# A change to a kernel

A Trainium2 kernel in Tile. Each change is traced through the code before it is run; then its result is given, and at the end why.

## The inputs

From the reference program:

~~~python
D_MODEL = 1024
BATCH = 1
SEQ = 256
DEPTH = 2
CHUNK = 64
MEM_LEN = 256
Q_BLOCK = 128
N_MIXERS = 2
DA_HEADS = 6
DA_HEAD_DIM = 64
DA_WIDTH = DA_HEADS * 2 * DA_HEAD_DIM
HG_HEADS = 6
HG_KEY_DIM = 128
HG_VAL_DIM = 128
HG_KEY_WIDTH = HG_HEADS * HG_KEY_DIM
HG_VAL_WIDTH = HG_HEADS * HG_VAL_DIM
MEM_HEADS = 4
MEM_HEAD_DIM = 64
MEM_WIDTH = MEM_HEADS * MEM_HEAD_DIM
MIX_WIDTH = DA_WIDTH + MEM_WIDTH
D_FF_DENSE = 2816
N_EXPERTS = 8
TOP_K = 2
D_FF_EXPERT = 3584
EPS = 1e-6
MASK_VALUE = -1e30
N_A = (DEPTH + 1) // 2
N_B = DEPTH // 2
kernel_name = "hybrid_diffattn_hgrn2_moe_trunk"
F32 = jnp.float32
_drawn_inputs = setup_inputs
def setup_inputs(seed: int = 0) -> dict:
    key = jax.random.key(seed)
    ks = iter(jax.random.split(key, 40))
    D = D_MODEL
    res = (2.0 * DEPTH) ** -0.5
    def nrm(shape, scale):
        return jax.random.normal(next(ks), shape, F32) * scale
    def gain(shape):
        return 1.0 + 0.02 * jax.random.normal(next(ks), shape, F32)
    return {
        "x": nrm((BATCH, SEQ, D), 1.0),
        "mem": nrm((BATCH, MEM_LEN, D), 1.0),
        "a_norm_mix": gain((N_A, D)),
        "a_w_in": nrm((N_A, D, 3 * DA_WIDTH + MEM_WIDTH), D ** -0.5),
        "a_lam_q1": nrm((N_A, DA_HEAD_DIM), 0.1),
        "a_lam_k1": nrm((N_A, DA_HEAD_DIM), 0.1),
        "a_lam_q2": nrm((N_A, DA_HEAD_DIM), 0.1),
        "a_lam_k2": nrm((N_A, DA_HEAD_DIM), 0.1),
        "a_subln": gain((N_A, 2 * DA_HEAD_DIM)),
        "a_mem_norm": gain((N_A, D)),
        "a_w_mem_kv": nrm((N_A, D, 2 * MEM_WIDTH), D ** -0.5),
        "a_w_out": nrm((N_A, MIX_WIDTH, D), MIX_WIDTH ** -0.5 * res),
        "b_norm_mix": gain((N_B, D)),
        "b_w_in": nrm((N_B, D, 2 * HG_KEY_WIDTH + 2 * HG_VAL_WIDTH + MEM_WIDTH), D ** -0.5),
        "b_lb_logits": nrm((N_B, HG_KEY_WIDTH), 0.5),
        "b_out_norm": gain((N_B, HG_VAL_DIM)),
        "b_mem_norm": gain((N_B, D)),
        "b_w_mem_kv": nrm((N_B, D, 2 * MEM_WIDTH), D ** -0.5),
        "b_w_out": nrm((N_B, HG_VAL_WIDTH + MEM_WIDTH, D), (HG_VAL_WIDTH + MEM_WIDTH) ** -0.5 * res),
        "dense_norm": gain((N_A, D)),
        "dense_w_gate_up": nrm((N_A, D, 2 * D_FF_DENSE), D ** -0.5),
        "dense_w_down": nrm((N_A, D_FF_DENSE, D), D_FF_DENSE ** -0.5 * res),
        "moe_norm": gain((N_B, D)),
        "moe_router": nrm((N_B, D, N_EXPERTS), D ** -0.5),
        "moe_w_gate_up": nrm((N_B, N_EXPERTS, D, 2 * D_FF_EXPERT), D ** -0.5),
        "moe_w_down": nrm((N_B, N_EXPERTS, D_FF_EXPERT, D), D_FF_EXPERT ** -0.5 * res),
        "final_norm": gain((D,)),
    }
def setup_inputs(seed=0):
    import zlib
    import numpy as np
    out = dict(_drawn_inputs(seed))
    spreads = {}
    factors = {'a_lam_k1': 3.43,
     'a_lam_q2': 3.707,
     'a_subln': 7.065,
     'a_mem_norm': 8.0,
     'b_norm_mix': 4.832,
     'b_out_norm': 24.296,
     'b_mem_norm': 27.337,
     'dense_norm': 4.795,
     'moe_norm': 11.164,
     'final_norm': 7.884}
    for name, (base, spread) in spreads.items():
        noise = np.random.default_rng([zlib.crc32(name.encode()), seed]).standard_normal(out[name].shape)
        drawn = base * np.exp(spread * noise) if base else spread * noise
        out[name] = __import__('jax').numpy.asarray(drawn.astype(out[name].dtype))
    for name, factor in factors.items():
        out[name] = (out[name] * factor).astype(out[name].dtype)
    return out
~~~

## The kernel

This version passes the check below. Parts that the changes do not touch are left out, as marked.

~~~python
import math
from contextlib import ExitStack
import numpy as np
import concourse.bass as bass
import concourse.tile as tile
from concourse import mybir
from concourse._compat import with_exitstack
F32 = mybir.dt.float32
F32R = mybir.dt.float32r
I32 = mybir.dt.int32
AF = mybir.ActivationFunctionType
ALU = mybir.AluOpType
AX = mybir.AxisListType
P = 128
D = 1024
S = 256
M = 256
KB = D // P
NH = 6
DW = 768
MH = 4
MD = 64
FFD = 2816
NE = 8
FFE = 3584
NJ = FFE // 512
CAP = 128
EPS = 1e-6
LAM0 = 0.8 - 0.6 * float(np.exp(-0.3 * 0))
SLOPES = [float(np.float32(2.0 ** (-8.0 * (i + 1) / NH))) for i in range(NH)]
BIG = 1e32
TINY = 2.0 ** -63
TW = 2048
C_ID, C_UP, C_ONE, C_IOTA, C_END = 0, 128, 256, 384, 512
T_DIST, T_END = 0, 384
R_SUB, R_ON, R_LAM, R_END = 0, 128, 256, 512
G_A, G_AM, G_D, G_B, G_BM, G_COLS = range(6)
RAW, RAW2, HL = 3, 8, 3
SB = 4
NT = 10 + 4 + 4 + 33 + 13 + 4
def _consts():
    c = np.zeros((P, C_END), np.float32)
    i = np.arange(P)
    c[:, C_ID:C_ID + P] = np.eye(P)
    c[:, C_UP:C_UP + P] = i[:, None] < i[None, :]
    c[:, C_ONE:C_ONE + P] = 1.0
    c[:, C_IOTA:C_IOTA + P] = i[None, :]
    t = np.zeros((P, T_END), np.float32)
    k = np.arange(S)
    for off, q0, nk in ((0, 0, 128), (128, 128, 256)):
        q = q0 + i
        d = np.abs(q[:, None] - k[None, :nk]).astype(np.float32)
        t[:, off:off + nk] = np.where(k[None, :nk] // 64 <= q[:, None] // 64, d, BIG)
    u = np.zeros((P, 9, P), np.float32)
    msk = np.zeros((P, 7, 64), np.int32)
    for l in range(8):
        b = 1 << l
        for tl in range(1 + (l == 7)):
            for col in range(P):
                g = tl * P + col
                mid = g // (2 * b) * (2 * b) + b
                tau = tl * P + i
                if g >= mid:
                    u[:, l + tl, col] = (tau >= mid) & (tau <= g)
                else:
                    u[:, l + tl, col] = (tau > g) & (tau < mid)
        if l < 7:
            n = np.arange(64)
            msk[:, l] = (i[:, None] // (2 * b) == n[None, :] // b) & (i[:, None] % (2 * b) < b)
    return c, t, u.reshape(P, 9 * P), msk.reshape(P, 7 * 64)
def _kb(w, c0, n=256):
    return w[:, c0:c0 + n].reshape(KB, P, n).transpose(1, 0, 2)
def _stream(i):
    out = []
    def add(a):
        out.append(np.ascontiguousarray(a).reshape(P, TW))
    aw, bw = i["a_w_in"][0], i["b_w_in"][0]
    kv = [i["a_w_mem_kv"][0], i["b_w_mem_kv"][0]]
# ... lines 79 to 87 stand in the diff
    for t in range(4):
        add(_kb(i["a_w_out"][0], 256 * t))
    gu, dn = i["dense_w_gate_up"][0], i["dense_w_down"][0]
    for f in range(FFD // 256):
        add(_kb(gu, 256 * f))
        add(_kb(gu, FFD + 256 * f))
        if f > 0:
            add(dn[256 * (f - 1):256 * f].reshape(2, P, D).transpose(1, 0, 2))
    add(dn[FFD - 256:].reshape(2, P, D).transpose(1, 0, 2))
    for c0 in (768, 1024, 1280, 2304, 2560, 2816, 3072, 0, 256, 512, 1536, 1792, 2048):
        add(_kb(bw, c0))
    for t in range(4):
        add(_kb(i["b_w_out"][0], 256 * t))
    gu, dn = i["moe_w_gate_up"][0], i["moe_w_down"][0]
    units = [(e, j) for e in range(NE) for j in range(NJ)]
    def down(e, j):
        for h in range(2):
            add(dn[e, 512 * j:512 * j + 512, 512 * h:512 * h + 512].reshape(4, P, 512).transpose(1, 0, 2))
    for e, j in units:
        for base in (0, FFE):
            for h in range(2):
                add(gu[e, 512 * h:512 * h + 512, base + 512 * j:base + 512 * j + 512].reshape(4, P, 512).transpose(1, 0, 2))
        down(e, j)
    return np.stack(out)
class Weights:
    def __init__(self, nc, wts, pool, order, side=None):
        self.nc, self.wts, self.order, self.side = nc, wts, order, side
        self.pool, self.more = pool, None
        self.loads = self.splits = self.used = self.turn = 0
        self.raw, self.ready, self.late = [], [], []
        self.limit = self.fine = len(order)
    def load(self, parts=1):
        if self.loads >= len(self.order):
            return
        if self.more is None or self.turn % (RAW + RAW2) < RAW:
            raw = self.pool.tile([P, TW], F32, tag="raw", bufs=RAW, name="raw")
        else:
            raw = self.more.tile([P, TW], F32, tag="raw2", bufs=RAW2, name="raw2")
        self.turn += 1
        w = TW // parts
        self.raw.append(raw)
        src = self.wts[self.order[self.loads]]
        self.loads += 1
        return [lambda c=c: self.nc.sync.dma_start(raw[:, c:c + w], src[:, c:c + w]) for c in range(0, TW, w)]
    def cut(self, n):
        return 1 if n < self.fine else 2 if n < len(self.order) - 1 else 4
    def issue(self):
        for dma in self.load(self.cut(self.loads)) or ():
            dma()
    def pieces(self, parts):
        while self.loads <= self.splits:
            self.issue()
        raw = self.raw.pop(0)
        hi = self.pool.tile([P, TW], F32R, tag="hi", bufs=HL, name="hi")
        lo = self.pool.tile([P, TW], F32R, tag="lo", bufs=HL, name="lo")
        self.splits += 1
        self.ready.append((hi, lo))
        w = TW // parts
        def first(c):
            self.nc.scalar.activation(hi[:, c:c + w], raw[:, c:c + w], AF.Copy)
        def rest(c):
            self.nc.vector.tensor_tensor(out=lo[:, c:c + w], in0=raw[:, c:c + w], in1=hi[:, c:c + w].bitcast(F32), op=ALU.subtract)
# ... lines 150 to 152 left out
    def split(self, parts=1):
        if self.splits >= len(self.order):
            return
        for first, rest in self.pieces(parts):
            first()
            if self.side is not None and parts == 1:
                self.late.append(rest)
                self.side.after(3, self.catch_up)
            else:
                rest()
# ... lines 163 to 165 left out
    def next(self, held=0):
        while self.splits < min(self.used - held + HL, self.limit):
            self.split(self.cut(self.splits))
# ... lines 169 to 174 left out
        self.todo, self.n, self.at, self.base = [], 0, 0, 0
    def phase(self):
        self.base = self.at
    def add(self, pos, fn, *args):
        self.after(self.base + pos - self.at, fn, *args)
# ... lines 180 to 193 left out
def trunk(ctx, tc, xT_in, memT_in, wts, gcols, grows, rows, lbl, router, cst_in, tab_in, u_in, msk_in, out):
    nc = tc.nc
    V, A, T, G = nc.vector, nc.scalar, nc.tensor, nc.gpsimd
# ... lines 197 to 199 left out
    wp = ctx.enter_context(pool("wp", "left"))
# ... lines 201 to 205 left out
    def pb():
        return ps.tile([P, 512], F32, tag="b", bufs=2, name="pb")
    def pc():
        return ps.tile([P, 512], F32, tag="c", bufs=3, name="pc")
    side = Side()
    W = Weights(nc, wts, wp, list(range(NT + NE * NJ * 6)), side)
# ... lines 212 to 218 left out
    W.order[NT:] = moe_order
    def mm3(o, sh, sl, mh, ml, first, last):
        T.matmul(o, lhsT=sh, rhs=mh, start=first, stop=False)
        T.matmul(o, lhsT=sh, rhs=ml, start=False, stop=False)
        T.matmul(o, lhsT=sl, rhs=mh, start=False, stop=last)
    def split(hi, lo, src):
        A.activation(hi, src, AF.Copy)
        V.tensor_tensor(out=lo, in0=src, in1=hi.bitcast(F32), op=ALU.subtract)
    def v2(o):
        return o.rearrange("p (a b) -> p a b", a=2)
    def rstd_of(ss, n, width):
        m = main.tile([P, 4], F32, name="meansq", bufs=4)
        r = main.tile([P, 4], F32, name="rstd", bufs=8)
        V.tensor_scalar(m[:, :width], ss, 1.0 / n, EPS, op0=ALU.mult, op1=ALU.add)
        G.tensor_tensor(out=r[:, :width], in0=m[:, :width], in1=nhalf[:, :width], op=ALU.pow)
        return r
    def scaled_blocks(hi, lo, xT, gi, ks):
        for k in ks:
            gk = gc[:, gi * KB + k:gi * KB + k + 1]
            A.activation(hi[:, k], xT[:, k], AF.Copy, scale=gk)
            V.scalar_tensor_tensor(lo[:, k], xT[:, k], gk, hi[:, k].bitcast(F32), op0=ALU.mult, op1=ALU.subtract)
    class Norm:
        def __init__(self):
            self.sq = {}
        def square(self, xT, ks):
            n = ks[0] // 2
            self.sq[n] = t1.tile([P, 2, S], F32, name="sq", bufs=3)
            A.activation(self.sq[n], xT[:, ks[0]:ks[0] + 2], AF.Square)
        def sum(self, ks):
            n = ks[0] // 2
            if n:
                V.tensor_tensor(out=self.sq[n], in0=self.sq[n], in1=self.sq[n - 1], op=ALU.add)
        def reduce(self):
            self.o = pc()
            for h in range(2):
                for i in range(2):
                    T.matmul(self.o[:, i:i + 1], lhsT=self.sq[KB // 2 - 1][:, h, i * P:(i + 1) * P], rhs=one,
                             start=h == 0 and i == 0, stop=h == 1 and i == 1)
        def rsqrt(self):
            self.r = rstd_of(self.o[:, 0:2], D, 2)
        def diag(self):
            self.dg = t1.tile([P, 2, P], F32, name="dg")
            for i in range(2):
                V.tensor_scalar(self.dg[:, i], ident, self.r[:, i:i + 1], None, op0=ALU.mult)
        def spread(self):
            o = pc()
            T.matmul(o[:, :S], lhsT=cst[:, C_ONE:C_ONE + P], rhs=self.dg.rearrange("p a b -> p (a b)"), start=True, stop=True)
            self.row = t1.tile([P, S], F32, name="row", bufs=2)
            A.activation(self.row, o[:, :S], AF.Copy)
        def blocks(self, at, xT, ks):
            side.after(at, self.square, xT, ks)
            side.after(at + 2, self.sum, ks)
        def plan(self, at, diag=5, spread=7):
            for d, fn in ((0, self.reduce), (2, self.rsqrt), (diag, self.diag), (spread, self.spread)):
                side.after(at + d, fn)
    def hilo():
        return (main.tile([P, KB, S], F32R, tag="hh", name="hh"), main.tile([P, KB, S], F32R, tag="hl", name="hl"))
    ALLK = tuple(range(KB))
    def group(o, act, w, tok, b, ks, first, last):
        hh, hl = act
        wh, wl = w
        for n, k in enumerate(ks):
# ... lines 281 to 288 left out
    def taken(held=0):
        return tuple(t.rearrange("p (k n) -> p k n", k=KB) for t in W.next(held))
    def product(act, tok):
        w = taken()
        o = v2(pa())
        for b in range(2):
            group(o, act, w, tok, b, ALLK, True, True)
        return o
    def products_staged(act, tok, stages, n):
        ws = [taken(m) for m in range(n)]
        os = [v2(pa()) for _ in range(n)]
        for m, ks in enumerate(stages):
# ... lines 301 to 304 left out
    def times_row(dst, o, row):
        V.tensor_tensor(out=dst, in0=o, in1=row.unsqueeze(1).to_broadcast([P, 2, S]), op=ALU.mult)
    def times_col(dst, o, r):
        for i in range(2):
            A.activation(dst[:, i], o[:, i], AF.Copy, scale=r[:, i:i + 1])
    def transposed(hi, lo, m, k2):
        o = pc()
        for k in range(2):
            for i in range(2):
                c = (2 * k2 + k) * P
                T.transpose(out=o[:, k * S + i * P:k * S + i * P + P], in_=m[:, i, c:c + P], identity=ident)
        split(hi[:, 2 * k2:2 * k2 + 2].rearrange("p a b -> p (a b)"),
              lo[:, 2 * k2:2 * k2 + 2].rearrange("p a b -> p (a b)"), o)
    class Softmax:
# ... lines 319 to 326 left out
        def exps(self):
            self.r = self.pl.tile([P, 4], F32, name="sm", bufs=4)
            n = 0
            for src in self.srcs:
                for m in range(src.shape[1]):
                    A.activation(self.s[:, n], src[:, m], AF.Exp, bias=self.mx[:, n:n + 1], scale=self.scale,
                                 accum_out=self.r[:, n:n + 1])
# ... lines 334 to 336 left out
    class MemAttention(Softmax):
        def __init__(self, pl, nb, banks, i, mixed):
            self.pl, self.nb, self.banks, self.i, self.mixed, self.pT, self.om = pl, nb, banks, i, mixed, {}, {}
        def scores(self, qm, km):
            i = self.i
            self.o = [self.banks(), self.banks()]
            for h2 in range(2):
                for hh in range(2):
                    rs = slice(hh * MD, hh * MD + MD)
                    T.matmul(self.o[hh][:, h2 * M:(h2 + 1) * M], lhsT=qm[rs, h2, i * P:(i + 1) * P], rhs=km[rs, h2],
                             start=True, stop=True)
        def maximum(self):
            s = self.pl.tile([P, MH, M], F32, tag="s", bufs=self.nb, name="sm_s")
            self.maxima(self.pl, s, [v2(self.o[0]), v2(self.o[1])], MD ** -0.5)
        def turn(self, hh):
            pt = pc()
            for h2 in range(2):
                for m in range(2):
                    n = h2 * 2 + m
                    T.transpose(out=pt[:, n * P:(n + 1) * P], in_=self.s[:, hh * 2 + h2, m * P:(m + 1) * P], identity=ident)
            self.pT[hh] = self.pl.tile([P, 4, P], F32, name="pT", bufs=2)
            A.activation(self.pT[hh].rearrange("p a b -> p (a b)"), pt, AF.Copy)
        def values(self, hh, vm):
            om = pc()
            for h2 in range(2):
                h = h2 * 2 + hh
                for m in range(2):
                    T.matmul(om[:, h2 * MD:(h2 + 1) * MD], lhsT=self.pT[hh][:, h2 * 2 + m], rhs=vm[:, m, h * MD:(h + 1) * MD],
                             start=m == 0, stop=m == 1)
            self.om[hh] = om
        def scaled(self, hh):
            V.tensor_tensor(out=self.mixed[:, self.i, DW:].rearrange("p (h2 hh d) -> p h2 hh d", h2=2, hh=2)[:, :, hh],
                            in0=self.om[hh][:, :P].rearrange("p (h d) -> p h d", h=2),
                            in1=self.r[:, 2 * hh:2 * hh + 2].unsqueeze(2).to_broadcast([P, 2, MD]), op=ALU.mult)
        def plan(self, at, qm, km, vm):
            side.add(at, self.scores, qm, km)
            side.add(at + 2, self.maximum)
            side.add(at + 5, self.exps)
            side.add(at + 9, self.invert)
            for hh in range(2):
                side.add(at + 9 + 2 * hh, self.turn, hh)
                side.add(at + 12 + 2 * hh, self.values, hh, vm)
                side.add(at + 13 + 2 * hh, self.scaled, hh)
    t1s = ExitStack()
    t1 = t1s.enter_context(pool("t1", "right"))
    gc = keep.tile([P, G_COLS * KB], F32, name="gc")
    xT = main.tile([P, KB, S], F32, tag="xT", name="xT")
    cst = keep.tile([P, C_END], F32, name="cst")
    rw = t1.tile([P, R_END], F32, name="rw")
    ident = cst[:, C_ID:C_ID + P]
    nhalf = keep.tile([P, 4], F32, name="nhalf")
    V.memset(nhalf, -0.5)
    ready = keep.tile([P, 1], F32, name="ready")
    A.activation(ready, nhalf[:, 0:1], AF.Exp)
    one = keep.tile([P, 1], F32, name="one")
    V.memset(one, 1.0)
    memT = keep.tile([P, KB, S], F32, tag="x", name="memT")
    nc.sync.dma_start(gc, gcols)
    with pool("ta", "right") as ta:
        tab = ta.tile([P, T_END], F32, name="tab")
        for h, dma in enumerate(W.load(4)):
            nc.sync.dma_start(xT[:, 2 * h:2 * h + 2], xT_in[:, 2 * h:2 * h + 2])
            dma()
        for n in range(2):
            for dma in W.load(4):
                dma()
        nc.sync.dma_start(cst, cst_in)
        act = hilo()
        for q, (first, rest) in enumerate(W.pieces(4)):
# ... lines 406 to 424 stand in the diff
        qT = ta.tile([P, 6, S], F32, name="qT")
        kT = ta.tile([P, 6, S], F32, name="kT")
        vt = ta.tile([P, 2, DW], F32, name="vt")
        qm = ta.tile([P, 2, S], F32, name="qm")
        mixed = t1.tile([P, 2, D], F32, tag="mixed", name="mixed")
        def scalars():
            ljunk = ta.tile([P, 64], F32, name="ljunk")
            for n in range(2):
                a = rw[:, R_LAM + n * 128:R_LAM + n * 128 + 64]
                b = rw[:, R_LAM + n * 128 + 64:R_LAM + n * 128 + 128]
                V.scalar_tensor_tensor(ljunk, a, 1.0, b, op0=ALU.mult, op1=ALU.mult, accum_out=lam[:, n:n + 1])
            A.activation(lam[:, 0:2], lam[:, 0:2], AF.Exp)
            V.scalar_tensor_tensor(lam[:, 2:3], lam[:, 1:2], -LAM0, lam[:, 0:1], op0=ALU.add, op1=ALU.subtract)
            V.tensor_scalar(sub, rw[:, R_SUB:R_SUB + P], 1.0 - LAM0, None, op0=ALU.mult)
        def lower():
            V.tensor_tensor(out=lb[:, 0], in0=lg, in1=lg, op=ALU.subtract)
            A.activation(lb[:, 0], lb[:, 0], AF.Exp)
            V.reciprocal(out=lb[:, 1], in_=lb[:, 0])
            V.tensor_tensor(out=lb[:, 0], in0=lb[:, 0], in1=lb[:, 1], op=ALU.mult)
            V.tensor_tensor(out=lb[:, 1], in0=lb[:, 0], in1=lb[:, 0], op=ALU.subtract)
            V.tensor_scalar(lb[:, 2], lb[:, 1], -1.0, 1.0, op0=ALU.mult, op1=ALU.add)
        class DiffAttention(Softmax):
            def __init__(self, t, i):
                self.t, self.i, self.nk = t, i, P * (i + 1)
            def scores(self):
                t, i, nk = self.t, self.i, self.nk
                self.o = [pb(), pb()]
                for h in range(2):
                    c = slice(h * nk, h * nk + nk)
                    for m in range(2):
                        rs = slice(m * 64, m * 64 + 64)
                        T.matmul(self.o[m][:, c], lhsT=qT[rs, 2 * t + h, i * P:(i + 1) * P], rhs=kT[rs, 2 * t + h, :nk],
                                 start=True, stop=True)
            def biased(self):
                t, i, nk = self.t, self.i, self.nk
                tb = tab[:, 0:128] if i == 0 else tab[:, 128:384]
                s = ta.tile([P, 4, S], F32, tag="s", bufs=SB, name="s")[:, :, :nk]
                for h in range(2):
                    for m in range(2):
                        V.scalar_tensor_tensor(s[:, 2 * h + m], tb, -8.0 * SLOPES[2 * t + h],
                                               self.o[m][:, h * nk:h * nk + nk], op0=ALU.mult, op1=ALU.add)
                self.maxima(ta, s, [s], 0.125)
            def combine(self):
                s, r = self.s, self.r
                self.invert()
                rl = ta.tile([P, 4], F32, name="rl", bufs=2)
                V.tensor_scalar(rl, r, lam[:, 2:3], None, op0=ALU.mult)
                for h in range(2):
                    V.tensor_scalar(s[:, 2 * h + 1], s[:, 2 * h + 1], rl[:, 2 * h + 1:2 * h + 2], None, op0=ALU.mult)
                    V.scalar_tensor_tensor(s[:, 2 * h], s[:, 2 * h], r[:, 2 * h:2 * h + 1], s[:, 2 * h + 1],
                                           op0=ALU.mult, op1=ALU.add)
            def turn(self):
                i, nk = self.i, self.nk
                pt = pc()
                for h in range(2):
                    for k in range(i + 1):
                        n = h * (i + 1) + k
                        T.transpose(out=pt[:, n * P:(n + 1) * P], in_=self.s[:, 2 * h, k * P:(k + 1) * P], identity=ident)
                self.aT = ta.tile([P, 2 * i + 2, P], F32, name=f"aT{i}", bufs=3)
                A.activation(self.aT, pt[:, :2 * nk].rearrange("p (a b) -> p a b", a=2 * i + 2), AF.Copy)
            def values(self):
                t, i = self.t, self.i
                self.o = pc()
                for h in range(2):
                    c = (2 * t + h) * P
                    for k in range(i + 1):
                        T.matmul(self.o[:, h * P:(h + 1) * P], lhsT=self.aT[:, h * (i + 1) + k], rhs=vt[:, k, c:c + P],
                                 start=k == 0, stop=k == i)
                self.ss = ta.tile([P, 2], F32, name="ss2", bufs=3)
                junk = ta.tile([P, P], F32, name="junk")
                for h in range(2):
                    A.activation(junk, self.o[:, h * P:(h + 1) * P], AF.Square, accum_out=self.ss[:, h:h + 1])
            def rms(self):
                self.r2 = rstd_of(self.ss, P, 2)
            def norm(self):
                t, i = self.t, self.i
                for h in range(2):
                    V.scalar_tensor_tensor(mixed[:, i, (2 * t + h) * P:(2 * t + h + 1) * P], self.o[:, h * P:(h + 1) * P],
                                           self.r2[:, h:h + 1], sub, op0=ALU.mult, op1=ALU.mult)
            def plan(self, p, v):
                i = self.i
                for pos, fn in ((p, self.scores), (p + 2, self.biased), (p + 5 + 2 * i, self.exps),
                                (p + 9 + 3 * i, self.combine), (p + 12 + 4 * i, self.turn), (v, self.values),
                                (v + 3, self.rms), (v + 6, self.norm)):
                    side.add(pos, fn)
        ma = [None, None]
        kmv = [[kp.tile([P, 2, M], F32, name=f"{c}{n}") for c in ("km", "vm")] for n, kp in ((0, ta), (1, t1))]
        def mem_scaled(n, ks):
            if ma[n] is None:
# ... lines 514 to 531 stand in the diff
            times_row((qT, kT)[n % 2][:, n // 2 * 2:n // 2 * 2 + 2], os[n] if n < 3 else product(act, False), nx.row)
# ... lines 533 to 544 stand in the diff
    with pool("td", "right") as td:
        nd = Norm()
        act = (td.tile([P, KB, S], F32R, name="dh"), td.tile([P, KB, S], F32R, name="dl"))
        def residual(t, o):
            ks = (2 * t, 2 * t + 1)
            V.tensor_tensor(out=xT[:, ks[0]:ks[0] + 2], in0=o, in1=xT[:, ks[0]:ks[0] + 2], op=ALU.add)
            scaled_blocks(*act, xT, G_D, ks)
            nd.blocks(1, xT, ks)
        os = products_staged(oact, False, ((0, 1, 2, 3), (6, 7), (4, 5)), 1)
        for t in range(4):
            residual(t, os[t] if t < 1 else product(oact, False))
        side.phase()
        nd.plan(7, 4, 8)
        def ff(first=False):
            sg = td.tile([P, 2, S], F32, name="sg", bufs=2)
            if first:
                og, ou = products_staged(act, False, ((0, 1, 2, 3, 4, 5), (6, 7)), 2)
                times_row(sg, og, nd.row)
                A.activation(sg, sg, AF.Silu)
            else:
                times_row(sg, product(act, False), nd.row)
                side.after(2, A.activation, sg, sg, AF.Silu)
                ou = product(act, False)
            up = td.tile([P, 2, S], F32, name="up", bufs=2)
            times_row(up, ou, nd.row)
            V.tensor_tensor(out=up, in0=up, in1=sg, op=ALU.mult)
            ah = td.tile([P, 2, S], F32R, name="ah", bufs=2)
            al = td.tile([P, 2, S], F32R, name="al", bufs=2)
            split(ah, al, up)
            return ah, al
        def ff_down(n, a):
            wh, wl = (t.rearrange("p (f n) -> p f n", f=2) for t in W.next())
            last = n == FFD // 256 - 1
            for c in range(KB):
                for f in range(2):
                    mm3(acc[c // 2][:, c % 2 * S:(c % 2 + 1) * S], wh[:, f, c * P:(c + 1) * P], wl[:, f, c * P:(c + 1) * P],
                        a[0][:, f], a[1][:, f], n == 0 and f == 0 and c % 2 == 0, last and f == 1 and c % 2 == 1)
                side.tick()
                if last and c % 2:
                    settle(c // 2)
        act_b = hilo()
        nb = Norm()
        def settle(c):
            ks = (2 * c, 2 * c + 1)
            sl = xT[:, 2 * c:2 * c + 2]
            V.tensor_tensor(out=sl, in0=v2(acc[c]), in1=sl, op=ALU.add)
            scaled_blocks(*act_b, xT, G_B, ks)
            nb.blocks(8 - c, xT, ks)
        prev = ff(True)
        acc = [pb(), pb(), pc(), pc()]
        for n in range(1, FFD // 256):
            cur = ff()
            ff_down(n - 1, prev)
            prev = cur
        ff_down(FFD // 256 - 1, prev)
        act = act_b
        side.phase()
        nb.plan(14, 4, 8)
    with pool("th", "right") as th:
        uc = th.tile([P, 9, P], F32R, name="uc")
        G.dma_start(uc, u_in.rearrange("p (l t) -> p l t", l=9))
        msk = th.tile([P, 7, 64], I32, name="msk")
# ... lines 607 to 610 left out
        qm = th.tile([P, 2, S], F32, name="qm")
# ... lines 612 to 615 left out
        def forget(t, o):
            fz = th.tile([P, 2, S], F32, name="fz")
            times_row(fz, o, nb.row)
            sl = slice(2 * t, 2 * t + 2)
            def gates():
                A.activation(sig[:, sl], fz, AF.Sigmoid)
                A.activation(kT[:, sl], fz, AF.Sigmoid, scale=-1.0)
# ... lines 623 to 628 left out
        def output_gate(t, o):
            for i in range(2):
                A.activation(gs[:, i, 2 * t:2 * t + 2].rearrange("p h t -> p (h t)"), o[:, i], AF.Sigmoid,
# ... lines 632 to 641 left out
        def logs():
            for h in range(NH):
                A.activation(sig[:, h], sig[:, h], AF.Ln, bias=lb[:, 1, h:h + 1], scale=lb[:, 2, h:h + 1])
        def turn_logs(h2):
            o = pc()
# ... lines 647 to 650 left out
            split(fh[:, :, 2 * h2:2 * h2 + 2], fl[:, :, 2 * h2:2 * h2 + 2], o.rearrange("p (i h t) -> p i h t", i=2, h=2))
        def turn_x(i, k4):
            o = pc()
            for k in range(4):
                T.transpose(out=o[:, k * P:(k + 1) * P], in_=xT[:, 4 * k4 + k, i * P:(i + 1) * P], identity=ident)
            A.activation(x[:, i, k4 * 512:(k4 + 1) * 512], o, AF.Copy)
        class Hgrn:
# ... lines 658 to 660 left out
            def decay(self, n):
                if n == 0:
                    self.e = [main.tile([P, 4, 2, 2, P], F32, tag="xT", name="e0")]
# ... lines 664 to 667 left out
                o = pb()
                for c0, c1, l0 in ((0, 4, 0),) if l4 == 0 else (((0, 4, 4),) if i == 0 else ((0, 3, 4), (3, 4, 8))):
                    rhs = uc[:, l0:l0 + c1 - c0].rearrange("p l t -> p (l t)")
                    ov = o[:, c0 * P:c1 * P]
                    T.matmul(ov, lhsT=fh[:, i, h], rhs=rhs, start=True, stop=False)
                    T.matmul(ov, lhsT=fl[:, i, h], rhs=rhs, start=False, stop=True)
                A.activation(self.e[l4][:, :, hh, i], o.rearrange("p (l t) -> p l t", l=4), AF.Exp)
            def qk(self):
                return (t[:, 2 * self.g:2 * self.g + 2].rearrange("p h t -> p (h t)") for t in (qT, kT))
            def diagonal(self):
                q2, k2 = self.qk()
                self.at = th.tile([P, 4, P], F32, name="att", bufs=2)
                o = pc()
                for n in range(4):
                    T.matmul(o[:, n * P:(n + 1) * P], lhsT=k2[:, n * P:(n + 1) * P], rhs=q2[:, n * P:(n + 1) * P],
# ... lines 683 to 685 left out
            def decayed(self, l):
                b = 1 << l
                q2, k2 = self.qk()
# ... lines 689 to 695 left out
                V.tensor_tensor(out=part(z, 0), in0=part(k2, 0), in1=part(el, 0), op=ALU.mult)
                self.z[l] = z, za
            def level(self, l):
                z, za = self.z[l]
                self.o[l] = o = pc()
# ... lines 701 to 708 left out
            def merge(self, l):
# ... lines 710 to 715 left out
                else:
                    self.a7 = th.tile([P, 2, P], F32, name="a7")
                    A.activation(self.a7, v2(o[:, :2 * P]), AF.Copy)
            def outer(self):
                o = self.ov = pc()
                for hh in range(2):
                    h = 2 * self.g + hh
                    vh = [vt[:, i, h * P:(h + 1) * P] for i in range(2)]
# ... lines 724 to 727 left out
                self.ss = th.tile([P, 4], F32, name="ss4", bufs=2)
                junk = t1.tile([P, P], F32, tag="dg", name="junk")
                for n in range(4):
                    A.activation(junk, o[:, n * P:(n + 1) * P], AF.Square, accum_out=self.ss[:, n:n + 1])
            def rms(self):
                self.r = rstd_of(self.ss, P, 4)
            def norm(self):
                for n in range(4):
                    i, h = n // 2, 2 * self.g + n % 2
                    V.scalar_tensor_tensor(mixed[:, i, h * P:(h + 1) * P], self.ov[:, n * P:(n + 1) * P], self.r[:, n:n + 1],
                                           gs[:, i, h], op0=ALU.mult, op1=ALU.mult)
            def plan(self, at, step, out_at):
                for n in range(8):
                    side.add(at + n, self.decay, n)
                side.add(at + 5, self.diagonal)
                for l in range(8):
                    p0 = at + 7 + int(step * l)
                    side.add(p0, self.decayed, l)
                    side.add(p0 + 2, self.level, l)
                    side.add(p0 + 3, self.merge, l)
                side.add(out_at, self.outer)
                side.add(out_at + 2, self.rms)
                side.add(out_at + 5, self.norm)
# ... lines 751 to 759 left out
        for g, (p0, v0) in enumerate(((62, 90), (75, 98), (88, 109))):
            hg[g].plan(p0, 1.4, v0)
        first, second = products_staged(act, False, ((0, 1, 2, 3), (4, 5), (6, 7)), 2)
        third = product(act, False)
# ... lines 764 to 767 left out
        mixed = t1.tile([P, 2, D], F32, tag="mixed", name="mixed")
        gs = th.tile([P, 2, NH, P], F32, name="gs")
        for t in range(3):
            output_gate(t, product(act, True))
        times_row(qm, product(act, False), nb.row)
        for i in range(2):
            MemAttention(th, 2, pa, i, mixed).plan(57 + 8 * i, qm, *kmv[1])
        for t in range(3):
            times_row(qT[:, 2 * t:2 * t + 2], product(act, False), nb.row)
        vt = th.tile([P, 2, DW], F32, tag="sg", name="vt")
        for t in range(3):
            times_col(vt[:, :, t * 256:(t + 1) * 256], product(act, True), nb.r)
        side.run(side.base + 107)
        oact = hilo()
        for k2 in (3, 0, 1):
            transposed(*oact, mixed, k2)
# ... lines 784 to 789 left out
        transposed(*oact, mixed, 2)
# ... lines 791 to 794 left out
    W.more = ctx.enter_context(pool("raw2", "right"))
    W.turn = RAW
    for _ in range(RAW2):
        W.issue()
    xgh = main.tile([P, 2, D], F32R, tag="xT", name="xgh")
    xgl = mo.tile([P, 2, D], F32R, name="xgl")
    ss = mo.tile([P, 2, 4], F32, name="ss8")
    o_lg = pb()
# ... lines 803 to 807 left out
    A.activation(count_by.rearrange("p a b -> p (a b)"), cst[:, C_UP:C_UP + 2 * P], AF.Copy)
# ... lines 809 to 812 left out
        V.tensor_tensor(out=xs, in0=o[:, ts_], in1=xs, op=ALU.add)
        xg = scaled[t, tb] = mo.tile([P, 2, 256], F32, tag="ahm", name="xg", bufs=3)
        V.tensor_tensor(out=xg[:, ts_], in0=xs, in1=grow[:, cs_].unsqueeze(1).to_broadcast([P, len(tb), 256]), op=ALU.mult)
    def route_turn(t, tb):
        o = pc()
# ... lines 818 to 823 left out
        A.activation(xgT[:, :, ts_], o.rearrange("p (k i n) -> p k i n", k=2, i=2)[:, :, ts_], AF.Copy)
        turned[t, tb] = xgT
    def route_split(t, tb):
        cs_ = slice(t * 256, (t + 1) * 256)
        ts_ = slice(tb[0], tb[-1] + 1)
        split(xgh[:, ts_, cs_], xgl[:, ts_, cs_], scaled[t, tb][:, ts_])
# ... lines 830 to 835 left out
    def squares(t):
        cs_ = slice(t * 256, (t + 1) * 256)
        junk = mo.tile([P, 512], F32, tag="sgm", bufs=2, name="junk")[:, :256]
        for i in range(2):
            A.activation(junk, x[:, i, cs_], AF.Square, accum_out=ss[:, i, t:t + 1])
    turned, scaled = {}, {}
    for t in range(4):
# ... lines 843 to 846 left out
        elif t < 3:
            o = product(oact, True)
# ... lines 849 to 864 left out
    W.split()
# ... lines 866 to 874 left out
    V.tensor_tensor(out=eq, in0=lj, in1=le, op=ALU.is_equal)
    V.tensor_tensor(out=gt, in0=lj, in1=le, op=ALU.is_gt)
    V.tensor_tensor(out=eq, in0=eq, in1=low.unsqueeze(1).to_broadcast([P, 2, NE, NE]), op=ALU.mult)
    V.tensor_tensor(out=gt, in0=gt, in1=eq, op=ALU.add)
    V.tensor_reduce(out=rank, in_=gt, axis=AX.X, op=ALU.add)
    V.tensor_scalar(sel_r, rank, 1.5, None, op0=ALU.is_lt)
    o = pc()
# ... lines 882 to 887 left out
    class Gather:
        def __init__(self, e, pos, cr):
            self.e, self.pos, self.cr = e, pos, cr
        def onehot(self):
# ... lines 892 to 894 left out
            self.x = main.tile([P, 2, KB, P], F32R, tag="hh" if self.e % 2 == 0 else "hl", name="xs")
            self.t = {}
        def rows(self, q):
            o = pc()
# ... lines 899 to 903 left out
            A.activation(self.t[q], o[:, :256], AF.Copy)
        def turn(self, q):
            o = pc()
            for k in range(2):
                T.transpose(out=o[:, k * P:(k + 1) * P], in_=self.t[q][:, k * P:(k + 1) * P], identity=ident)
            split(self.x[:, 0, 2 * q:2 * q + 2].rearrange("p a b -> p (a b)"),
# ... lines 910 to 915 left out
        def scales(self):
            o = pc()
# ... lines 918 to 923 left out
            A.activation(self.gT, v2(o[:, :2 * P]), AF.Copy)
            self.cs = mo.tile([P, 2], F32, name="cs", bufs=2)
            A.activation(self.cs, o[:, 2 * P:2 * P + 2], AF.Copy)
# ... lines 927 to 933 left out
    W.catch_up()
# ... lines 935 to 937 left out
    o2 = pc()
# ... lines 939 to 941 left out
    V.tensor_reduce(out=s2, in_=ss, axis=AX.X, op=ALU.add)
    rx = rstd_of(s2, D, 2)
    mx = mo.tile([P, 2], F32, name="mxm")
    V.tensor_reduce(out=mx, in_=lg, axis=AX.X, op=ALU.max)
    comb = mo.tile([P, 2, NE], F32, name="comb")
    den = mo.tile([P, 2], F32, name="den")
    V.tensor_tensor(out=comb, in0=lg, in1=mx.unsqueeze(2).to_broadcast([P, 2, NE]), op=ALU.subtract)
    for i in range(2):
        A.activation(comb[:, i], comb[:, i], AF.Exp, scale=rx[:, i:i + 1])
    V.tensor_tensor(out=comb, in0=comb, in1=sel, op=ALU.mult)
    V.tensor_reduce(out=den, in_=comb, axis=AX.X, op=ALU.add)
    V.reciprocal(out=den, in_=den)
    V.tensor_tensor(out=den, in0=den, in1=rx[:, 0:2], op=ALU.mult)
    V.tensor_tensor(out=cr[:, :, :, 0], in0=comb, in1=den.unsqueeze(2).to_broadcast([P, 2, NE]), op=ALU.mult)
    V.tensor_tensor(out=cr[:, :, :, 1], in0=sel, in1=rx[:, 0:2].unsqueeze(2).to_broadcast([P, 2, NE]), op=ALU.mult)
    most = mo.tile([P, 1], F32, name="most")
    mosti = mo.tile([P, 1], I32, name="mosti")
    V.tensor_reduce(out=most, in_=o2[:, :NE], axis=AX.X, op=ALU.max)
# ... lines 960 to 964 left out
    class Unit:
# ... lines 966 to 971 left out
        def silu(self):
            self.sg = mo.tile([P, 512], F32, name="sgm", bufs=2)
            A.activation(self.sg, self.og, AF.Silu, scale=self.ga.cs[:, 1:2])
# ... lines 975 to 980 left out
        def turn(self):
            o = pc()
# ... lines 983 to 985 left out
            split(*(t.rearrange("p a b -> p (a b)") for t in self.a), o)
        def down(self, c, w):
            if self.j == 0:
                self.y.append(pb())
# ... lines 990 to 993 left out
    class Scatter:
        def __init__(self, ga, y):
            self.ga, self.y, self.s = ga, y, {}
        def split(self, c):
            self.s[c] = mo.tile([P, 512], F32R, tag="ahm", bufs=3, name="yh"), mo.tile([P, 512], F32R, tag="alm", bufs=3, name="yl")
            split(*self.s[c], self.y[c])
        def add(self, c, i):
            yh, yl = self.s[c]
            o = pc()
            T.matmul(o, lhsT=self.ga.gT[:, i], rhs=yh, start=True, stop=False)
            T.matmul(o, lhsT=self.ga.gT[:, i], rhs=yl, start=False, stop=True)
            sl = x[:, i, c * 512:(c + 1) * 512]
            V.tensor_tensor(out=sl, in0=o, in1=sl, op=ALU.add)
        def split_half(self, n):
            self.s[2 + n] = yh, yl = tuple(mo.tile([P, 512], F32R, tag=t, bufs=3, name="y2")[:, :256] for t in ("ahm", "alm"))
            split(yh, yl, self.y[1][:, n * 256:n * 256 + 256])
        def add_half(self, n):
            yh, yl = self.s[2 + n]
            o = v2(pc())
# ... lines 1013 to 1018 left out
    def squares_of(c, w, n):
        junk = mo.tile([P, 512], F32, tag="sgm", bufs=2, name="junk")[:, :w]
        for i in range(2):
            if n < 2:
                A.activation(junk, x[:, i, c:c + w], AF.Square, accum_out=ssf[:, i, n:n + 1])
            else:
                V.scalar_tensor_tensor(junk, x[:, i, c:c + w], 1.0, x[:, i, c:c + w], op0=ALU.mult, op1=ALU.mult,
                                       accum_out=ssf[:, i, n:n + 1])
    def experts(W, pos, cr, ga):
        prev, scat = None, None
        for e in range(NE):
            y = []
            gn = Gather(e + 1, pos, cr) if e + 1 < NE else None
            for j in range(NJ):
                u = Unit(ga, j, y)
                last = e == NE - 1 and j == NJ - 1
                if last:
                    W.limit -= 3
                if gn is not None and j == 3:
                    gn.onehot()
                for h in range(2):
                    u.gate(h, W.next())
# ... lines 1041 to 1050 left out
                for h in range(2):
                    u.up(h, W.next())
# ... lines 1053 to 1057 left out
                if last:
                    W.limit += 1
                if prev is not None:
                    for c in range(2):
                        prev.down(c, W.next())
                        if last and c == 0:
                            u.turn()
                            W.limit += 2
                        if prev.j == NJ - 1:
                            if c == 0:
                                scat = Scatter(prev.ga, prev.y)
                            scat.split(c)
# ... lines 1070 to 1074 left out
        prev.down(0, W.next())
        scat = Scatter(prev.ga, prev.y)
        scat.split(0)
        prev.down(1, W.next())
# ... lines 1079 to 1086 left out
    W.side = None
    W.fine = len(W.order) - 8
    grow = mo.tile([P, D], F32, name="grow")
    nc.sync.dma_start(grow, bass.AP(tensor=grows.tensor, offset=grows.offset + D, ap=[[0, P], [1, D]]))
    experts(W, pos, cr, g0)
# ... lines 1092 to 1094 left out
        V.tensor_scalar(pos, pos, float(CAP), None, op0=ALU.subtract)
# ... lines 1096 to 1100 left out
    res = main.tile([P, 2, D], F32, tag="xT", name="res")
    s2 = mo.tile([P, 2], F32, name="s2")
    V.tensor_reduce(out=s2, in_=ssf, axis=AX.X, op=ALU.add)
# ... lines 1104 to 1109 left out
def kernel(**inputs):
# ... lines 1111 to 1115 left out
    arrays = {
        "xT": f(i["x"][0].T.reshape(KB, P, S).transpose(1, 0, 2)),
        "memT": f(i["mem"][0].T.reshape(KB, P, S).transpose(1, 0, 2)),
        "wts": _stream(i),
        "gcols": np.concatenate([i[n][0].reshape(KB, P).T for n in ("a_norm_mix", "a_mem_norm", "dense_norm", "b_norm_mix",
# ... lines 1121 to 1125 left out
        "router": f(i["moe_router"][0].reshape(KB, P, NE).transpose(1, 0, 2)),
# ... lines 1127 to 1136 left out
~~~

## The check

Each version is built for the chip and then run in the instruction-level simulator with its race detector on. The run must end, and the outputs must be finite and agree with the reference within bounds. A version can fail by a data race, a semaphore race, a deadlock, NaN or inf, wrong values, a read of memory that it has not written, or a refusal by the build. The simulator fills memory that was never written with NaN and refuses most reads of bytes that still belong to an earlier tile. Tile gives a tile its slot at its first write; tiles of one tag take their slots in the order in which the code first writes them, while other ready work may be reordered; a deadlock over slots is found when the kernel is built.

## Change 1, to the kernel above

~~~diff
--- before.py
+++ after.py
@@ -79,9 +79,11 @@
     for t in range(3):
         add(_kb(aw, 256 * t))
         add(_kb(aw, 768 + 256 * t))
+    add(_kb(aw, 1536))
+    add(_kb(aw, 2304))
     for t in range(2):
         add(_kb(kv[0], 256 * t))
-    for c0 in (2304, 1536, 1792, 2048):
+    for c0 in (1792, 2048):
         add(_kb(aw, c0))
     for t in range(2):
         add(_kb(kv[1], 256 * t))
@@ -406,19 +408,19 @@
             scaled_blocks(*act, xT, G_A, (2 * q, 2 * q + 1))
             first()
             rest()
+        W.split(4)
         nc.sync.dma_start(tab, tab_in)
         nc.sync.dma_start(rw, bass.AP(tensor=rows.tensor, offset=rows.offset, ap=[[0, P], [1, R_END]]))
+        nx, nm = Norm(), Norm()
+        for k in range(0, KB, 2):
+            nx.square(xT, (k, k + 1))
+            nx.sum((k, k + 1))
+        W.split(4)
         nc.sync.dma_start(memT, memT_in)
         lg = t1.tile([P, NH], F32, name="lg")
         nc.sync.dma_start(lg, lbl)
         wr = keep.tile([P, KB, NE], F32, name="wr")
         nc.sync.dma_start(wr, router)
-        W.split(4)
-        nx, nm = Norm(), Norm()
-        for k in range(0, KB, 2):
-            nx.square(xT, (k, k + 1))
-            nx.sum((k, k + 1))
-        W.split(4)
         lam = ta.tile([P, 4], F32, name="lam")
         lb = t1.tile([P, 3, NH], F32, name="lb")
         sub = ta.tile([P, P], F32, name="sub")
@@ -514,18 +516,18 @@
                 ma[n] = ta.tile([P, KB, S], F32R, name="mh"), ta.tile([P, KB, S], F32R, name="ml")
             scaled_blocks(*ma[n], memT, (G_AM, G_BM)[n], ks)
         for k in range(0, KB, 2):
-            nm.blocks(24 + k, memT, (k, k + 1))
+            nm.blocks(38 + 3 * k // 2, memT, (k, k + 1))
         nx.plan(13, 5, 9)
-        nm.plan(36, 6, 14)
+        nm.plan(52, 5, 10)
         side.add(25, scalars)
         side.add(27, lower)
-        for u, p0 in enumerate((26, 34, 42, 50, 58, 66)):
-            DiffAttention(u // 2, u % 2).plan(p0, 82 + 8 * (u // 2) + 2 * (u % 2))
-        for n, p0 in ((0, 34), (1, 74)):
+        for u, v0 in enumerate((62, 64, 90, 92, 98, 100)):
+            DiffAttention(u // 2, u % 2).plan(26 + 10 * u, v0)
+        for n, p0 in ((0, 41), (1, 74)):
             for k in range(0, KB, 2):
-                side.add(p0 + 2 * k, mem_scaled, n, (k, k + 1))
+                side.add(p0 + 3 * k, mem_scaled, n, (k, k + 1))
         for i in range(2):
-            MemAttention(ta, SB, pb, i, mixed).plan(77 + 7 * i, qm, *kmv[0])
+            MemAttention(ta, SB, pb, i, mixed).plan(83 + 7 * i, qm, *kmv[0])
         pairs = tuple((k, k + 1) for k in range(0, KB, 2))
         os = [products_staged(act, False, pairs, 1)[0] for _ in range(2)] + [product(act, False)]
         for n in range(6):
@@ -533,12 +535,15 @@
         def mem_kv(n):
             times_row(kmv[n][0], product(ma[n], False), nm.row)
             times_col(kmv[n][1], product(ma[n], True), nm.r)
+        def values(t):
+            times_col(vt[:, :, t * 256:(t + 1) * 256], product(act, True), nx.r)
+        values(0)
+        times_row(qm, product(act, False), nx.row)
         mem_kv(0)
-        times_row(qm, product(act, False), nx.row)
-        for t in range(3):
-            times_col(vt[:, :, t * 256:(t + 1) * 256], product(act, True), nx.r)
+        values(1)
+        values(2)
         oact = hilo()
-        for k2, p0 in ((0, 95), (1, 101), (3, 104), (2, 108)):
+        for k2, p0 in ((0, 97), (1, 102), (3, 107), (2, 109)):
             side.add(p0, transposed, *oact, mixed, k2)
         mem_kv(1)
         side.run()
~~~

### Trace

**Step 1. Hunks.**
- `_stream`: `aw` blocks 1536 and 2304 move ahead of the two `kv[0]` blocks; 1792 and 2048 follow.
- Start-up: `W.split(4)` twice and the `nx` squares move ahead of several `nc.sync` loads. Touches tags `raw`, `hi`, `lo`, `sq`, and `tab`, `rw`, `memT`, `lg`, `wr`.
- Side plan: new positions for `nm`, `DiffAttention`, `mem_scaled` and `MemAttention`. Touches `s`, `aT0`, `aT1`, `mh`, `ml` and PSUM tags `b`, `c`.
- Products: `values(0)`, `qm`, `mem_kv(0)`, `values(1)`, `values(2)`, then `mem_kv(1)`.
- `transposed` moves to 97, 102, 107, 109.

**Step 2. Do the weight blocks match their consumers?** Six q/k blocks alternate 256t and 768+256t, which the unchanged n loop consumes. The seventh is 1536 (v0) for `values(0)`, the eighth 2304 for `qm`. The ninth and tenth are `kv[0]` for `mem_kv(0)`, then 1792 and 2048 for `values(1)` and `values(2)`, then `kv[1]`. The total is 6+2+2+2+2 = 14, equal to the 10+4 at the head of `NT`. Every product meets its own block.

**Step 3. Start-up.** Three blocks are loaded by `W.load(4)` before the first `pieces(4)`, so the two splits find raw tiles: `loads` is at least 3 against `splits` 1 and 2. With parts 4, `rest()` runs at once because the late branch needs `parts == 1`. Tag `hi` has `HL` = 3 slots for three splits. The squares read `xT`, whose loads precede them. `memT`, `lg`, `wr`, `tab` and `rw` are still loaded before their first readers in code, at tick 25 or later. A raw refill waits only on splits of data loaded earlier, so no loop arises on the sync queue.

**Step 4. Clock.** The tick lines in `group` are omitted. Eight ticks per product fit the old plan: v0 was the tenth product, ending at 80, with values at 82; v1 ended at 88 with values at 90; v2 at 96 with 98. New ends under that estimate: q/k 48, v0 56, qm 64, km 72, vm 80, v1 88, v2 96, `mem_kv(1)` 104 and 112.

**Step 5. Norm rows.** `nx.plan(13, 5, 9)` creates the row at 22, before the first `times_row` at 24. `nm.blocks` squares at 38, 41, 44, 47, with the last sum at 49. Reduce is at 52, rsqrt 54, diag 57, spread 62. `mem_kv(0)` first reads `nm.row` at 72. Tag `sq` has three slots, and each sum ends the life of the tile before; `nx.sq[3]` is read at 13, before the `nm` tiles begin at 38.

**Step 6. DiffAttention.** u=0: scores 26 (qT/kT at 24), turn 38, values 62 (vt0 at 56), norm 68. u=2: scores 46, turn 58, values 90 after v1 at 88. u=5: scores 76, biased 78, exps 83, combine 88, turn 92, values 100 after v2 at 96, norm 106. Tag `s` lives are 28-38, 38-52, 48-58, 58-72, 68-78, 78-92, plus memory attention 85-94 and 92-101: at most three of `SB` = 4. `aT0` is written at 38, 58, 78 and `aT1` at 52, 72, 92: three tiles in three slots each.

**Step 7. MemAttention.** i=0: scores 83 (qm at 64, km at 72), maximum 85, exps 88, turns 92 and 94, values 95 and 97 (vm at 80), scaled 96 and 98. i=1 is seven later, with scaled at 103 and 105. Tag `b`: u=5 is read out at 78, the first pair lasts 83 to 88, the second starts at 90. The two slots suffice.

**Step 8. Tag `c`, three slots.** Values held: 62-68 and 64-70, with the spread at 62 using the third. Later 90-96, 92-98, 98-104, 100-106, with short turn, `om` and transpose tiles in the remaining slot. At 102 an `om` (freed by `scaled` at 103) and `transposed` for k2=1 compete beside two held tiles. Can that lock? `scaled` needs only its matmuls and the inverted sums, no new `c` tile, so the slot returns.

**Step 9. Output transposes.** k2=0 at 97 needs norms at 68 and 70. k2=1 at 102 needs 96 and 98. k2=3 at 107 needs the memory part at 105. k2=2 at 109 needs 104 and 106. `oact = hilo()` comes after `values(2)`, the last reader of `act`, so the reuse of `hh` and `hl` follows in code.

**Step 10. `ma` tiles.** `mem_scaled` for n=0 runs at 41, 47, 53, 59, before km starts at 64. For n=1 it runs at 74, 80, 86, 92, before 96. But the vm product still reads `ma[0]` from 72 to 80. The tags are `mh` and `ml`, and the pool's default `bufs` is in omitted lines. Would one slot overwrite live data? No: the slot is released only after all accessors of `ma[0]`, so the first write to `ma[1]` is held until vm's matmuls finish.

**Step 11. Does that hold close a cycle?** In strict code order it might: V's combine of u=4 at 75 stands behind the held lo write, and the turn at 78 stands before the last vm matmuls. Yet the vm matmuls use weights taken at 72, a `pa` bank and `ma[0]`, none derived from `ma[1]`. Combine is likewise independent of it. Ready work may pass the write waiting for its slot, so the dependence graph has no cycle; only the schedule stretches.

**Step 12. Remaining reads.** `nx.r` must last to the `times_col` at 96 and `nm.r` to 112. Tag `rstd` has eight slots, and nx, nm and six units make exactly eight. `row` has two slots for two rows. `ss2` has three slots with lives 90-93, 92-95, 98-101, 100-103. The shapes and engines of `values(t)` are those of the loop it replaces.

**Step 13. Forecast.** The riskiest access is the write of `ma[1]` at 74 while `ma[0]` is still read; `product(ma[n], True)` depends on nothing in `ma[1]`, so it completes and frees the slot. Stream order, readiness and slot counts all close. The remaining doubt is the hidden tick count and pool default. The version is expected to pass.

Verdict before the run: it passes the check (chance of passing: 80 in 100).

### Result

The version deadlocked.

~~~text
DeadlockException: Deadlock detected!
Tile raw_975 (needed by I-976, InstDMACopy from kernel.py::133) is waiting for a slot of tag 'raw' (without tag= or offset=, a tile's tag is its name) of pool 'wp' (bufs=3); all of that tag's slots are held by raw_670, raw_780, raw_875.
Tile mh_955 (needed by I-957, InstActivation from kernel.py::240) is waiting for a slot of tag 'mh' (without tag= or offset=, a tile's tag is its name) of pool 'ta' (bufs=1); all of that tag's slots are held by mh_553.
If the tiles on a line above must be live at the same time, raise bufs= for their tag or give some of them another tag.
  line 1138, in kernel: with tile.TileContext(nc) as tc:
~~~

## Trying a fix

Tag `mh` of pool `ta` has one slot, held by mh_553, which is `ma[0]`; the waiting mh_955 is `ma[1]`, first written at 74. The change moved `mem_kv(0)` to ticks 64 to 80, so `product(ma[0], True)` still has matmuls after that write in the code. Behind the held write and its `lo` partner stands the Vector combine of unit 4 at 75, and its turn at 78 precedes the last of those matmuls. The raw wait is likely secondary, weight splits standing behind the same write. The first write must follow tick 80, and all four parts must precede 96. A second `ta` slot would cost unseen space. The same slip stands at 102: units 4 and 5 and `om` fill tag `c` when `transposed` asks for a fourth tile, ahead of `scaled` at 103.

~~~diff
--- before.py
+++ after.py
@@ -524,7 +524,7 @@
         for u, v0 in enumerate((62, 64, 90, 92, 98, 100)):
             DiffAttention(u // 2, u % 2).plan(26 + 10 * u, v0)
-        for n, p0 in ((0, 41), (1, 74)):
+        for n, p0, step in ((0, 41, 3), (1, 82, 2)):
             for k in range(0, KB, 2):
-                side.add(p0 + 3 * k, mem_scaled, n, (k, k + 1))
+                side.add(p0 + step * k, mem_scaled, n, (k, k + 1))
         for i in range(2):
             MemAttention(ta, SB, pb, i, mixed).plan(83 + 7 * i, qm, *kmv[0])
@@ -544,5 +544,5 @@
         values(2)
         oact = hilo()
-        for k2, p0 in ((0, 97), (1, 102), (3, 107), (2, 109)):
+        for k2, p0 in ((0, 97), (1, 101), (3, 107), (2, 109)):
             side.add(p0, transposed, *oact, mixed, k2)
         mem_kv(1)
~~~

The four `ma[1]` parts now fall at 82, 86, 90 and 94, after the last read of `ma[0]` near 80 and before `mem_kv(1)` at 96. The transpose for k2=1 falls at 101, after the norms at 96 and 98 and before `om` at 102. No tile or slot is added. The left-out tick lines could shift these positions, and another wait may have been hidden, but the margins match those for `ma[0]`, so a pass is likelier than not. Chance of passing: 82 in 100.

The patched version passed the check.

The run confirms that the patch cures the fault for the check; the patched version was not run on a chip. It gives up no overlap of `ma[1]` scaling with the vm product, since the one slot allowed none. The move from 102 to 101 was never tested alone, and its claim guesses how left-out `Side` lines order equal positions. "the margins match those for `ma[0]`" is false: 94 to 96 leaves two ticks, 59 to 64 five.

## Why change 1 failed

The rule that decides the case is that a tag with one slot takes its next first write only after the last use of the tile that holds it. It comes from the printed message and from the way Tile gives slots. In the original kernel `mem_kv(0)` directly followed the six q/k products, 48 to 64, so a first write at 74 was safe. Which instructions held the remaining reads of `ma[0]` back behind that write is inferred, not printed.

On a chip. The build stops while the instructions are being ordered, so no program exists and nothing reaches a chip.

On a chip. The build stops while the instructions are being ordered, so no program exists and nothing reaches a chip.

The trace in hindsight. Step 10 found the exact overlap and answered only that no live data is overwritten, because "the slot is released only after all accessors". That release is the wait itself. Step 11 then wrote down the likely cycle and dismissed it with "Ready work may pass the write waiting for its slot". It assumed that everything needed would in fact pass, although the allowance is only that ready work may be reordered.

The printed lines gave the warning: `mem_kv(0)` moved and `(1, 74)` stayed. The `mh` tile call carries no `bufs=`, unlike the `s`, `aT` and `ss2` calls that ask for several slots. Step 13 repeated the false closure by saying that the product "completes and frees the slot".

Step 8 also deserved more care at 102, where it counted two held tiles, an `om` and a transpose tile against three slots. No run shows a fault there, and the patched version moves that transpose to 101.

To carry over. When a consumer is moved later in a hand-timed schedule, recompute the last read of each tile it uses against the first write of the next tile of the same tag. Where every slot of the tag is still held, be it one slot or several, a first write traced before the last read that would free one should count as a deadlock risk, not be closed by assumed reordering.
